# A change to a kernel

A Trainium2 kernel in raw Bass. Each change is traced through the code before it is run; then its result is given, and at the end why.

## The inputs

From the reference program:

~~~python
D_MODEL = 2048
BATCH = 1
SEQ = 512
DEPTH = 1
W_CONV = D_MODEL // 2
CONV_GROUPS = 8
W_MLSTM = D_MODEL - W_CONV
N_HEADS_M = 4
HEAD_DIM_M = W_MLSTM // N_HEADS_M
CONV_WIDTH = 3
CHUNK = 64
D_FF = 5632
LN_EPS = 1e-5
HEAD_NORM_EPS = 1e-6
N_IN = 3 * W_CONV + 4 * W_MLSTM + 2 * N_HEADS_M
kernel_name = "hybrid_shortconv_mlstm_convffn_deepnorm"
_drawn_inputs = setup_inputs
def setup_inputs(seed: int = 0) -> dict:
    key = jax.random.key(seed)
    ks = jax.random.split(key, 16)
    beta = (8 * DEPTH) ** -0.25
    nrm = jax.random.normal
    x = nrm(ks[0], (BATCH, SEQ, D_MODEL), jnp.float32)
    col_scale = jnp.ones((N_IN,), jnp.float32)
    col_scale = col_scale.at[2 * W_CONV:3 * W_CONV].set(beta)
    col_scale = col_scale.at[3 * W_CONV + 2 * W_MLSTM:3 * W_CONV + 3 * W_MLSTM].set(beta)
    w_in = nrm(ks[1], (DEPTH, D_MODEL, N_IN), jnp.float32) * (D_MODEL ** -0.5) * col_scale
    b_i = 0.1 * nrm(ks[2], (DEPTH, N_HEADS_M), jnp.float32)
    b_f = jnp.linspace(3.0, 6.0, N_HEADS_M, dtype=jnp.float32) + 0.1 * nrm(ks[3], (DEPTH, N_HEADS_M), jnp.float32)
    b_gates = jnp.concatenate([b_i, b_f], axis=-1)
    w_sc_conv = nrm(ks[4], (DEPTH, CONV_WIDTH, W_CONV), jnp.float32) * (CONV_WIDTH ** -0.5)
    mh_gain = 1.0 + 0.02 * nrm(ks[5], (DEPTH, W_MLSTM), jnp.float32)
    w_out = nrm(ks[6], (DEPTH, D_MODEL, D_MODEL), jnp.float32) * (D_MODEL ** -0.5) * beta
    ln1_g = 1.0 + 0.02 * nrm(ks[7], (DEPTH, D_MODEL), jnp.float32)
    ln1_b = 0.02 * nrm(ks[8], (DEPTH, D_MODEL), jnp.float32)
    w_up = nrm(ks[9], (DEPTH, D_MODEL, 2 * D_FF), jnp.float32) * (D_MODEL ** -0.5)
    w_ffn_conv = nrm(ks[10], (DEPTH, CONV_WIDTH, 2 * D_FF), jnp.float32) * (CONV_WIDTH ** -0.5)
    b_ffn_conv = 0.02 * nrm(ks[11], (DEPTH, 2 * D_FF), jnp.float32)
    w_down = nrm(ks[12], (DEPTH, D_FF, D_MODEL), jnp.float32) * (D_FF ** -0.5) * beta
    ln2_g = 1.0 + 0.02 * nrm(ks[13], (DEPTH, D_MODEL), jnp.float32)
    ln2_b = 0.02 * nrm(ks[14], (DEPTH, D_MODEL), jnp.float32)
    return {"x": x, "w_in": w_in, "b_gates": b_gates, "w_sc_conv": w_sc_conv,
            "mh_gain": mh_gain, "w_out": w_out, "ln1_g": ln1_g, "ln1_b": ln1_b,
            "w_up": w_up, "w_ffn_conv": w_ffn_conv, "b_ffn_conv": b_ffn_conv,
            "w_down": w_down, "ln2_g": ln2_g, "ln2_b": ln2_b}
def setup_inputs(seed=0):
    import zlib
    import numpy as np
    out = dict(_drawn_inputs(seed))
    spreads = {}
    factors = {'mh_gain': 21.367,
     'ln1_g': 2.709,
     'ln1_b': 2.721,
     'b_ffn_conv': 6.774,
     'ln2_g': 7.7,
     'ln2_b': 7.74}
    for name, (base, spread) in spreads.items():
        noise = np.random.default_rng([zlib.crc32(name.encode()), seed]).standard_normal(out[name].shape)
        drawn = base * np.exp(spread * noise) if base else spread * noise
        out[name] = __import__('jax').numpy.asarray(drawn.astype(out[name].dtype))
    for name, factor in factors.items():
        out[name] = (out[name] * factor).astype(out[name].dtype)
    return out
~~~

## The kernel

This version passes the check below. Parts that the changes do not touch are left out, as marked.

~~~python
from contextlib import ExitStack
import concourse.bass as bass
from concourse import mybir
F32 = mybir.dt.float32
F32R = mybir.dt.float32r
ALU = mybir.AluOpType
ACT = mybir.ActivationFunctionType
P = 128
SEQ, D, W_CONV, W_ML, D_FF = 512, 2048, 1024, 1024, 5632
HEADS = 4
HD = W_ML // HEADS
TW = 2048
KD = D // P
NS = SEQ // P
ALPHA = 2.0 ** 0.25
# ... lines 16 to 18 left out
NF = D_FF // P
GROUPS = NF - 1
ORDER = ("P1", "P2", "P6", "P5", "P7", "P3", "P4")
NP = len(ORDER)
N_UP = NP * GROUPS
AHEAD = 2
CHUNK_PAIRS = [4, 4, 4, 4, 4, 2]
CHUNKS = len(CHUNK_PAIRS)
SLOT0 = [NP * sum(CHUNK_PAIRS[:c]) for c in range(CHUNKS + 1)]
# ... lines 28 to 34 stand in the diff
TAIL_PARTS = [(0, 0, TAIL[0]), (1, 0, TAIL[1]), (2, 0, TAIL[2]), (3, 0, 896), (3, 896, TAIL[3])]
PIECES = 8
# ... lines 37 to 43 left out
N_MIX = len(MIX)
N_OUT = 2 * KD
OUT0 = N_MIX
FF0 = N_MIX + N_OUT
# ... lines 48 to 64 left out
        for _ in range(SECOND[half][k // 2]):
# ... lines 66 to 80 left out
KB = 1024
XB = 16512
WR = XB + 112 * KB
RR = WR + 60 * KB
SM = RR + 32 * KB
def build(nc, x_t, x_rows, w_mix, w_out, w_up, w_down, b_gates, conv_w, gain, ln1_cols, ffn_conv,
          ln1_rows, ln2_rows, ident_in, head_rows_in, causal_in, out):
    ctx = ExitStack()
    with ctx:
        def at(name, shape, offset, dt=F32):
            return nc.alloc_sbuf_tensor_at(name, shape, dt, offset=offset)
        def sem(name):
            return ctx.enter_context(nc.semaphore(name))
        ident = at("ident", [P, P], SM)
        causal = at("causal", [P, P], SM + 512)
        fc = at("fc", [P, 2 * NF * 4], SM + 1024)
# ... lines 97 to 127 left out
        xb = at("xb", [P, NP, 2, 8, 256], XB, F32R)
# ... lines 129 to 134 left out
        t3raw = at("t3raw", [P, 8, 256], XB + 72 * KB)
        t4raw = at("t4raw", [P, 8, 256], RR)
        unit = [at("unit_even", [P, 5, 1024], WR + 24 * KB), at("unit_odd", [P, 5, 1024], WR)]
# ... lines 138 to 141 left out
        hid = [at(f"hid{i}", [P, 2, SEQ], RR + (16 + 4 * i) * KB) for i in range(2)]
        yy = at("yy", [P, 2, SEQ], RR + 24 * KB)
        prod = [at(f"prod{i}", [P, SEQ], RR + (28 + 2 * i) * KB) for i in range(2)]
# ... lines 145 to 153 stand in the diff
        hy = at("hy", [P, 4, 256], WR + 8 * KB)
        hb12 = at("hb12", [P, 4, 256], WR + 12 * KB)
        hb21 = at("hb21", [P, 4, 256], WR + 16 * KB)
        hb22 = at("hb22", [P, 4, 256], RR + 12 * KB)
        hc = [at("hc0", [P, 2, 4, 256], RR, F32R), at("hc1", [P, 2, 4, 256], WR, F32R)]
        dslot_hi = slot_hi + [at("dslot_hi3", [P, 1024], RR + 16 * KB, F32R), at("dslot_hi4", [P, 1024], RR + 24 * KB, F32R)]
        dslot_lo = slot_lo + [at("dslot_lo3", [P, 1024], RR + 20 * KB, F32R), at("dslot_lo4", [P, 1024], RR + 28 * KB, F32R)]
        ln_rows = at("ln_rows", [P, 2, D], XB + 32 * KB)
        ps = ctx.enter_context(nc.psum_tensor("ps", [P, 8, 512], F32))
        zn_dram = nc.dram_tensor("zn_dram", (NS, P, D), F32).ap()
        res_dram = nc.dram_tensor("res_dram", (NS, P, D), F32).ap()
        h_dram = nc.dram_tensor("h_dram", (NF, P, SEQ), F32).ap()
        g_x0, g_x1 = (stream[0:HEADS, g:g + 768] for g in (G_X0, G_X1))
# ... lines 167 to 179 left out
        ln2_in = sem("ln2_in")
        x_hi, x_lo = sem("x_hi"), sem("x_lo")
        tile_hi, tile_lo, tile_done = sem("tile_hi"), sem("tile_lo"), sem("tile_done")
# ... lines 183 to 196 left out
        x1_turned, x1_full_act, x1_full_dve = sem("x1_turned"), sem("x1_full_act"), sem("x1_full_dve")
        x1_h, x1_lo_pool, x1_lo_dve = sem("x1_h"), sem("x1_lo_pool"), sem("x1_lo_dve")
# ... lines 199 to 207 stand in the diff
        silu_done, prod_ready = sem("silu_done"), sem("prod_ready")
# ... lines 209 to 219 stand in the diff
        added = sem("added")
        tail_bias, tail_normed, tail_step = sem("tail_bias"), sem("tail_normed"), sem("tail_step")
# ... lines 222 to 243 left out
        def unit_of(n):
            return n // NP + 1, n % NP
        def loads_before(m):
            return (m - 1) // 2
        def up_bank(m, i):
            return (2 if m % 2 else 5) + {"P2": 1, "P5": 2, "P3": 2}.get(ORDER[i], 0)
        def down_slots():
            return [(c, i, p) for c in range(CHUNKS) for i in range(NP) for p in range(CHUNK_PAIRS[c])]
# ... lines 252 to 257 stand in the diff
            for lag in (1, 2):
                eng.wait_ge(step, count + lag)
                last = eng.scalar_tensor_tensor(dst[:, lag:SEQ], src[:, 0:SEQ - lag], pars[2 - lag],
                                                dst[:, lag:SEQ], ALU.mult, ALU.add)
# ... lines 262 to 265 left out
        def _(sp):
            def load(src, n, s):
# ... lines 268 to 297 left out
            load(w_up[0], FF0, FF0)
            load(w_up[1], FF0 + 1, FF0 + 1)
# ... lines 300 to 316 stand in the diff
            def load_residual(r):
                half, c = r // NS, r % NS
                at_cols = slice(1024 * half, 1024 * half + 1024)
                if r:
                    sp.wait_ge(res_out, 16 * r)
                if c == 0:
                    for j in range(2):
                        sp.dma_start(res_gb[:, j, :], ln1_rows[j, at_cols].partition_broadcast(P)).then_inc(res_gb_in, 16)
                sp.wait_ge(zn_out[c], 16)
                sp.dma_start(res_z[:, :], zn_dram[c, :, at_cols]).then_inc(res_z_in, 16)
            def store_residual(r):
# ... lines 328 to 350 stand in the diff
                for i in range(2):
                    sp.wait_ge(h_out[i], 16 * ((t + pairs + 1 - i) // 2))
                sp.dma_start(dst[:, 0:pairs, :],
                             h_dram[t:t + pairs, :, 256 * (b % 2):256 * (b % 2) + 256].rearrange("k p t -> p k t")
                             ).then_inc(hb_in[b], 16)
            store_hidden(GROUPS - 2)
            sp.wait_ge(up_lo, NP * (GROUPS - 1))
            load_block(0, A11, da11)
# ... lines 359 to 365 stand in the diff
            sp.wait_ge(up_lo, N_UP)
            load_hidden(0, 2, hb21)
            load_hidden(0, 1, hb12)
            for half in range(2):
                sp.wait_ge(up_done, N_UP - NP + 5 + half)
                sp.dma_start(acc[:, 2 * half:2 * half + 2, :],
# ... lines 372 to 396 stand in the diff
            for n, (f, a, b) in enumerate(TAIL_PARTS):
                c = FIN[f]
                if f == NS - 1 and b == TAIL[f]:
                    sp.wait_ge(out_pool, NS)
                    sp.dma_start(out[c * P:(c + 1) * P, b:D], acc[:, c, b:D]).then_inc(stored, 16)
                sp.wait_ge(out_dve, n + 1)
                sp.dma_start(out[c * P:(c + 1) * P, a:b], acc[:, c, a:b]).then_inc(stored, 16)
                if f < NS - 1:
                    sp.wait_ge(out_pool, f + 1)
                    sp.dma_start(out[c * P:(c + 1) * P, b:D], acc[:, c, b:D]).then_inc(stored, 16)
            sp.wait_ge(stored, 16 * (len(TAIL_PARTS) + NS))
        @block.gpsimd
        def _(pool):
# ... lines 410 to 414 left out
            for dst, src in ((ident[:, :], ident_in), (causal[:, :], causal_in), (bg[:, :], b_gates),
                             (head_rows[:, :, :], head_rows_in), (cw[:, :, :], conv_w), (gain_c[:, :], gain),
                             (ln1_c[:, :, :], ln1_cols), (fc[:, :], ffn_conv)):
                pool.dma_start(dst, src).then_inc(consts_in, 16)
# ... lines 419 to 421 left out
            pool.dma_start(rows[:, 2:4, :], x_rows[2:4].rearrange("c p n -> p c n")).then_inc(res_in[1], 16)
            for m in [*range(KD), *range(KD, 2 * KD, 2)]:
# ... lines 424 to 475 stand in the diff
                if c:
                    pool.wait_ge(hc_lo, NP * c)
                pool.tensor_tensor(hy[:, 0:g, :], hb12[:, 0:g, :], hb11[:, 0:g, :], ALU.subtract).then_inc(t1_down, 1)
            def down_t2(c, g):
                pool.wait_ge(hb_in[3], 16 * (c + 1))
                pool.wait_ge(t1_down, c + 1)
                pool.wait_ge(hc_lo, NP * c + 1)
                pool.tensor_tensor(hb11[:, 0:g, :], hb22[:, 0:g, :], hy[:, 0:g, :], ALU.subtract).then_inc(t2_down, 1)
            def down_t3(c, g):
                pool.wait_ge(hb_in[3], 16 * (c + 1))
                pool.wait_ge(t1_down, c + 1)
                pool.tensor_tensor(hb12[:, 0:g, :], hb22[:, 0:g, :], hb12[:, 0:g, :], ALU.subtract).then_inc(t3_down, 1)
            def down_t4(c, g):
                pool.wait_ge(hb_in[2], 16 * (c + 1))
# ... lines 490 to 517 stand in the diff
                pool.wait_ge(tail_normed, f + 1)
                pool.tensor_tensor(part, part, ln_rows[:, 0, TAIL[f]:D], ALU.mult).then_inc(tail_step, 1)
                pool.wait_ge(tail_step, f + 1)
                pool.tensor_tensor(part, part, ln_rows[:, 1, TAIL[f]:D], ALU.add).then_inc(out_pool, 1)
        @block.scalar
        def _(act):
            def split(n, s, third):
                act.wait_ge(raw_in[s % RAW], third * 16 + (16 if s % RAW else 0))
                if not (isinstance(n, int) and n < SPLIT):
                    act.wait_ge(tile_done, n - SPLIT + 1)
                act.activation(w_hi[:, s % SPLIT, :], raw[:, s % RAW, :], ACT.Copy).then_inc(tile_hi, 1)
# ... lines 529 to 636 left out
            def x1_full_piece(m):
# ... lines 638 to 641 left out
                act.activation(x1_piece(m), ps[:, x1_bank(m), m % 2 * 256:m % 2 * 256 + 256], ACT.Identity,
                               bias=ln1_c[:, 1, m % KD:m % KD + 1], scale=ln1_c[:, 0, m % KD:m % KD + 1]).then_inc(x1_full_act, 1)
# ... lines 644 to 660 left out
            def up_split(n):
                m, i = unit_of(n)
                if n >= 3:
# ... lines 664 to 675 stand in the diff
                if k == 0:
                    act.wait_ge(t_raw, 1)
# ... lines 678 to 680 left out
                if k == 2:
                    act.wait_ge(t_raw, 4)
# ... lines 683 to 689 stand in the diff
                if i == 0:
                    if g >= 2:
                        act.wait_ge(up_conv, 4 * (g - 1))
                    elif g == 0:
                        act.wait_ge(zn_out[2], 16)
                t, half = {"P1": (0, 0), "P6": (0, 1), "P5": (1, 1), "P4": (1, 0)}[ORDER[i]]
                act.wait_ge(up_done, n + 1)
                act.activation(hid[g % 2][:, t, 256 * half:256 * half + 256], ps[:, up_bank(m, i), 0:256],
                               ACT.Copy).then_inc(hid_act, 1)
            def first_tap(m, t):
                g = m - 1
                c = (2 * m + t) * 4
# ... lines 702 to 715 stand in the diff
            t_split(2)
            up_split(1)
            t_split(3)
            silu(0)
            for n in range(N_UP):
                m, i = unit_of(n)
                if n and ORDER[(n - 1) % NP] in ("P1", "P6", "P5", "P4"):
                    hid_copy(n - 1)
                if n + AHEAD < N_UP:
# ... lines 725 to 731 stand in the diff
                what = ORDER[i]
                if s < 3:
                    act.wait_ge(up_done, N_UP - 2 + s)
                elif s == 3:
                    act.wait_ge(up_conv, 4 * GROUPS)
                elif s == 4:
                    for k in range(2):
                        act.wait_ge(h_out[k], 16 * (NF // 2))
# ... lines 740 to 752 stand in the diff
                if k == 0:
                    act.wait_ge(res_out, 16 * PIECES)
                elif k == 1:
                    act.wait_ge(up_lo, N_UP)
                else:
                    act.wait_ge(down_done, slot_no(c, i - 1, 0) if i else SLOT0[c] - CHUNK_PAIRS[c - 1])
                    act.wait_ge(down_done, slot_no(c, i, 0) - (CHUNK_PAIRS[c] if i else CHUNK_PAIRS[c - 1]))
                if what in ("P1", "P2", "P3"):
                    act.wait_ge(hb_in[{"P1": 0, "P2": 2, "P3": 3}[what]], 16 * (c + 1))
# ... lines 762 to 768 stand in the diff
            first_tap(GROUPS, 0)
            first_tap(GROUPS, 1)
            for s in range(1, DOWN_AHEAD):
                down_split(s)
                if s == 1:
                    silu(GROUPS)
            for s in range(N_DOWN):
                c, i, p = DOWN[s]
                if p == 0:
                    k = NP * c + i + 1
# ... lines 779 to 782 left out
            for f, c in enumerate(FIN):
# ... lines 784 to 786 left out
                act.activation(part, part, ACT.Identity, bias=nbias[:, c:c + 1],
                               scale=rstd[:, c:c + 1]).then_inc(tail_normed, 1)
        @block.vector
        def _(dve):
            def split(n, s):
                dve.wait_ge(tile_hi, n + 1)
                if isinstance(n, int) and n == GATES:
                    both, src = (w[:, slot, :].rearrange("p (k n) -> p k n", k=KD)[:, :, P // 2:P]
# ... lines 795 to 807 left out
            def doubling(first, last, op, count):
                for s in range(first, last):
                    src, dst = (g_x0, g_x1) if s % 2 == 0 else (g_x1, g_x0)
# ... lines 811 to 1039 left out
            for k in range(KD + 2):
# ... lines 1041 to 1044 left out
                if k < KD and not full_on_act(m):
                    dve.wait_ge(x1_turned, m // 2 + 1)
                    dve.tensor_scalar(x1_piece(m), ps[:, x1_bank(m), m % 2 * 256:m % 2 * 256 + 256], ln1_c[:, 0, k:k + 1],
                                      ln1_c[:, 1, k:k + 1], ALU.mult, ALU.add).then_inc(x1_full_dve, 1)
                if k >= 2 and k % 2:
                    dve.wait_ge(x1_h, m - 1)
                    dve.tensor_tensor(x1_part(m - 2, 1), x1_piece(m - 2), x1_part(m - 2, 0).bitcast(F32),
                                      ALU.subtract).then_inc(x1_lo_dve, 1)
            def up_lo_part(n):
                m, i = unit_of(n)
                dve.wait_ge(up_hi, n + 1)
                dve.tensor_tensor(slot_lo[(n + 2) % 3][:, :], unit[m % 2][:, BLOCK[ORDER[i]], :],
                                  slot_hi[(n + 2) % 3][:, :].bitcast(F32), ALU.subtract).then_inc(up_lo, 1)
# ... lines 1058 to 1065 stand in the diff
                t, half, copies = {"P2": (0, 0, 1), "P7": (1, 1, 3), "P3": (0, 1, 2)}[ORDER[i]]
                x = hid[g % 2][:, t, 256 * half:256 * half + 256]
                dve.wait_ge(up_done, n + 1)
                dve.wait_ge(hid_act, 4 * g + copies)
                dve.tensor_tensor(x, x, ps[:, up_bank(m, i), 0:256], ALU.add).then_inc(hid_dve, 1)
            def later_taps(m, t):
                g = m - 1
                c = (2 * m + t) * 4
                dve.wait_ge(tap, 2 * g + t + 1)
                for lag in (1, 2):
                    if lag == 2:
                        dve.wait_ge(up_conv, 4 * g + 2 * t + 1)
                    dve.scalar_tensor_tensor(yy[:, t, lag:SEQ], hid[g % 2][:, t, 0:SEQ - lag], fc[:, c + 2 - lag:c + 3 - lag],
                                             yy[:, t, lag:SEQ], ALU.mult, ALU.add).then_inc(up_conv, 1)
# ... lines 1080 to 1096 left out
            dve.tensor_tensor(t4raw[:, :, :], x1b21[:, :, :], t2raw[:, :, :], ALU.subtract).then_inc(t_raw, 1)
            up_lo_part(0)
# ... lines 1099 to 1101 left out
            up_lo_part(1)
            t_lo_part(3)
            for c in range(2, NS):
                dve.wait_ge(zn_out[c], 16)
# ... lines 1106 to 1126 stand in the diff
            def hid_lo_part(c, i):
# ... lines 1128 to 1139 stand in the diff
                row, bank = 2 * th + u, (0 if k % 2 else 4) + 2 * u
                x = acc[:, row, 1024 * fd:1024 * fd + 1024]
                if k == NP * CHUNKS - 1:
                    dve.wait_ge(half_done, u + 1)
                else:
                    dve.wait_ge(down_done, slot_no(c, i, 0) + CHUNK_PAIRS[c])
                if k < 5:
# ... lines 1147 to 1153 stand in the diff
            def out_var(f, steps):
                c = FIN[f]
                dve.wait_ge(ln_step, 16 + steps)
                dve.bn_aggr(mv[:, c, :], bstat[:, c, :, :].rearrange("p a b -> p (a b)")).then_inc(ln_var, 1)
            def finish(f):
# ... lines 1159 to 1162 left out
                dve.scalar_tensor_tensor(nbias[:, c:c + 1], mv[:, c, 0:1], -1.0, rstd[:, c:c + 1], ALU.mult,
                                         ALU.mult).then_inc(tail_bias, 1)
                dve.wait_ge(ln2_in, 32)
                for n in [n for n, part in enumerate(TAIL_PARTS) if part[0] == f]:
                    _, a, b = TAIL_PARTS[n]
                    part = acc[:, c, a:b]
                    dve.scalar_tensor_tensor(part, part, mv[:, c, 0:1], ln_rows[:, 0, a:b], ALU.subtract,
                                             ALU.mult).then_inc(gained, 1)
                    dve.wait_ge(gained, n + 1)
                    dve.scalar_tensor_tensor(part, part, rstd[:, c:c + 1], ln_rows[:, 1, a:b], ALU.mult,
                                             ALU.add).then_inc(out_dve, 1)
            hid_lo_part(0, 0)
            down_lo_part(0)
            later_taps(GROUPS, 0)
            later_taps(GROUPS, 1)
# ... lines 1178 to 1185 stand in the diff
                c, i, p = DOWN[s]
                k = NP * c + i
                if p == 0 and k < last_k:
# ... lines 1189 to 1194 stand in the diff
                    if c == CHUNKS - 1 and ORDER[i - 1] in ("P2", "P7", "P3") and i:
                        dve.wait_ge(added, 2 * (k - 1) + p + 1)
                        out_stats(2 * th + p, fd)
# ... lines 1198 to 1201 left out
            dve.wait_ge(added, 2 * last_k + 1)
# ... lines 1203 to 1212 left out
        def _(pe):
# ... lines 1214 to 1224 left out
            def bank(b):
# ... lines 1226 to 1310 left out
            for n in range(CONV_LOOP0):
# ... lines 1312 to 1321 left out
                elif kind[0] == "qk":
                    _, h, j = kind
# ... lines 1324 to 1397 left out
            def up_product(n):
                m, i = unit_of(n)
                g, what = m - 1, ORDER[i]
# ... lines 1401 to 1427 left out
            def down_product(s):
                c, i, p = DOWN[s]
                what, g, k = ORDER[i], CHUNK_PAIRS[c], NP * c + i
# ... lines 1431 to 1442 left out
            def down_half(s, u):
                c, i, p = DOWN[s]
                what, g, k = ORDER[i], CHUNK_PAIRS[c], NP * c + i
# ... lines 1446 to 1472 left out
def kernel(**inputs):
# ... lines 1474 to 1483 left out
    at = {"b": 0, "c": W_CONV, "h": 2 * W_CONV, "q": 3 * W_CONV, "k": 3 * W_CONV + W_ML,
          "v": 3 * W_CONV + 2 * W_ML, "o": 3 * W_CONV + 3 * W_ML, "g": 3 * W_CONV + 4 * W_ML}
# ... lines 1486 to 1493 left out
        elif kind[0] in ("v", "o"):
# ... lines 1495 to 1501 left out
    w_up = a["w_up"][0].reshape(KD, P, 2, nf, P).transpose(3, 2, 1, 0, 4).reshape(2 * nf, P, TW)
# ... lines 1503 to 1505 left out
    w_down = np.stack([wd[tiles, :, cols].transpose(1, 0, 2).reshape(P, nf // 2 * 1024)
# ... lines 1507 to 1529 left out
    for name, shape in _SHAPES:
        given[name] = np.ascontiguousarray(arrays[name])
        assert given[name].shape == shape, name
        args.append(nc.dram_tensor(name, shape, F32, kind="ExternalInput").ap())
# ... lines 1534 to 1537 left out
~~~

## The check

Each version is built for the chip and then run in the instruction-level simulator with its race detector on. The run must end, and the outputs must be finite and agree with the reference within bounds. A version can fail by a data race, a semaphore race, a deadlock, NaN or inf, wrong values, a read of memory that it has not written, or a refusal by the build. The simulator fills memory that was never written with NaN and refuses most reads of bytes that still belong to an earlier tile.

## Change 1, to the kernel above

~~~diff
--- before.py
+++ after.py
@@ -28,7 +28,9 @@
 N_DOWN = SLOT0[CHUNKS]
 DOWN_SLOTS, DOWN_AHEAD = 5, 4
 A11, A12, A21, A22, AX = range(5)
-BLOCK = {"P1": A11, "P2": A12, "P6": A11, "P5": AX, "P7": A21, "P3": AX, "P4": A22}
+BLOCK = {"P1": A11, "P2": A12, "P6": AX, "P5": A21, "P7": A11, "P3": A12, "P4": A22}
+NEGATED = ("P6", "P5", "P4")
+FREED = [(A21, 3), (A11, 4), (A12, 5), (A22, 6)]
 TARGET = {"P1": (0, 0), "P2": (0, 0), "P6": (1, 0), "P5": (1, 1), "P7": (1, 1), "P3": (1, 0), "P4": (0, 1)}
 FIN = [2, 3, 0, 1]
 TAIL = [896, 960, 1152, 1536]
@@ -145,9 +147,9 @@
         res_gb = at("res_gb", [P, 2, 1024], RR)
         res_z = at("res_z", [P, 1024], RR + 12 * KB)
         da11 = at("da11", [P, 4, 1024], WR + 24 * KB)
-        da12 = at("da12", [P, 4, 1024], XB)
-        da21 = at("da21", [P, 4, 1024], XB + 16 * KB)
-        da22 = [at("da22a", [P, 4, 1024], XB + 32 * KB), at("da22b", [P, 4, 1024], XB + 96 * KB)]
+        da12 = at("da12", [P, 4, 1024], XB + 16 * KB)
+        da21 = at("da21", [P, 4, 1024], XB)
+        da22 = at("da22", [P, 4, 1024], XB + 32 * KB)
         dx = at("dx", [P, 4, 1024], XB + 48 * KB)
         acc = at("acc", [P, NS, D], XB + 64 * KB)
         hb11 = at("hb11", [P, 4, 256], WR + 40 * KB)
@@ -199,9 +201,10 @@
         rstd_step = sem("rstd_step")
         zn_out = [sem(f"zn_out{c}") for c in range(NS)]
         t_raw, t_hi, t_lo = sem("t_raw"), sem("t_hi"), sem("t_lo")
-        val_in = [sem(f"val_in{i}") for i in range(2)]
-        gate_in = [sem(f"gate_in{i}") for i in range(2)]
-        s1_up, s2_up, s3_up, s4_up = sem("s1_up"), sem("s2_up"), sem("s3_up"), sem("s4_up")
+        block_in = [[sem(f"block_in{b}_{i}") for i in range(2)] for b in range(4)]
+        s1_up = [sem(f"s1_up{i}") for i in range(2)]
+        s3_up = [sem(f"s3_up{i}") for i in range(2)]
+        s2_up, s4_up = sem("s2_up"), sem("s4_up")
         up_hi, up_lo, up_done = sem("up_hi"), sem("up_lo"), sem("up_done")
         hid_act, hid_dve = sem("hid_act"), sem("hid_dve")
         ff_step, tap, up_conv = sem("ff_step"), sem("tap"), sem("up_conv")
@@ -209,11 +212,12 @@
         h_out = [sem(f"h_out{i}") for i in range(2)]
         res_gb_in, res_z_in, res_scaled = sem("res_gb_in"), sem("res_z_in"), sem("res_scaled")
         res_mult, res_done, res_out = sem("res_mult"), sem("res_done"), sem("res_out")
-        da_in = [sem(f"da_in{i}") for i in range(3)]
-        da22_in = [sem(f"da22_in{i}") for i in range(2)]
+        da_in = [sem(f"da_in{i}") for i in range(4)]
         hb_in = [sem(f"hb_in{i}") for i in range(4)]
         acc_in = [sem(f"acc_in{i}") for i in range(2)]
-        s1_down, s2_down, s3_down, s4_down = sem("s1_down"), sem("s2_down"), sem("s3_down"), sem("s4_down")
+        s1_down = [sem(f"s1_down{i}") for i in range(2)]
+        s3_down = [sem(f"s3_down{i}") for i in range(2)]
+        s2_down, s4_down = sem("s2_down"), sem("s4_down")
         t1_down, t2_down, t3_down, t4_down = sem("t1_down"), sem("t2_down"), sem("t3_down"), sem("t4_down")
         hc_hi, hc_lo = sem("hc_hi"), sem("hc_lo")
         down_hi, down_lo, down_done, half_done = sem("down_hi"), sem("down_lo"), sem("down_done"), sem("half_done")
@@ -252,6 +256,18 @@
         def slot_no(c, i, p):
             return SLOT0[c] + i * CHUNK_PAIRS[c] + p
         DOWN = down_slots()
+        def sums_after(s):
+            c, i, p = DOWN[s]
+            g = CHUNK_PAIRS[c]
+            todo = []
+            if i == 0 and p == g - 1:
+                todo.append(("S2", c, g - 1))
+            if i in (1, 2, 3) and p == g - 1:
+                todo += [("S4", c, a) for a in {1: [0], 2: [1, 2], 3: [3]}[i] if a < g]
+            if i in (5, 6) and p == g - 1 and c + 1 < CHUNKS:
+                last = CHUNK_PAIRS[c + 1] - 1
+                todo += [("S2", c + 1, a) for a in {5: [0, 1], 6: [2]}[i] if a < last]
+            return todo
         block = ctx.enter_context(nc.Block())
         def conv_terms(eng, dst, src, pars, step, count):
             eng.tensor_scalar(dst[:, :], src[:, :], pars[2], pars[3], ALU.mult, ALU.add).then_inc(step, 1)
@@ -300,17 +316,9 @@
             for c in range(2):
                 sp.wait_ge(zn_ready, c + 1)
                 sp.dma_start(zn_dram[c], rows[:, c, :]).then_inc(zn_out[c], 16)
-            def load_unit(m):
-                if m == 1:
-                    sp.wait_ge(tile_lo, FF0 + 2)
-                elif m == 2:
-                    sp.wait_ge(tile_done, FF0 + 2)
-                else:
-                    sp.wait_ge(up_lo, NP * (m - 2))
-                sp.dma_start(unit[m % 2][:, A11:A12 + 1, :],
-                             w_up[2 * m].rearrange("p (b n) -> p b n", b=2)).then_inc(val_in[m % 2], 16)
-                sp.dma_start(unit[m % 2][:, A21:A22 + 1, :],
-                             w_up[2 * m + 1].rearrange("p (b n) -> p b n", b=2)).then_inc(gate_in[m % 2], 16)
+            def load_unit_block(m, b):
+                sp.dma_start(unit[m % 2][:, b, :], w_up[2 * m + b // 2][:, 1024 * (b % 2):1024 * (b % 2) + 1024]
+                             ).then_inc(block_in[b][m % 2], 16)
             def store_hidden(t):
                 sp.wait_ge(prod_ready, t + 1)
                 sp.dma_start(h_dram[t], prod[t % 2][:, :]).then_inc(h_out[t % 2], 16)
@@ -328,23 +336,30 @@
                 half, c = r // NS, r % NS
                 sp.wait_ge(res_done, r + 1)
                 sp.dma_start(res_dram[c, :, 1024 * half:1024 * half + 1024], res_z[:, :]).then_inc(res_out, 16)
-            load_unit(1)
+            sp.wait_ge(tile_lo, FF0 + 2)
+            for b, _ in FREED:
+                load_unit_block(1, b)
             for c in range(2, NS):
                 sp.wait_ge(zn_ready, c + 1)
                 sp.dma_start(zn_dram[c], rows[:, c, :]).then_inc(zn_out[c], 16)
-            load_unit(2)
+            sp.wait_ge(tile_done, FF0 + 2)
+            for b, _ in FREED:
+                load_unit_block(2, b)
             for m in range(1, GROUPS - 1):
                 store_hidden(m - 1)
-                load_unit(m + 2)
-                if m >= 3 and m % 2 and (m - 3) // 2 < PIECES:
-                    load_residual((m - 3) // 2)
-                if m >= 4 and m % 2 == 0 and (m - 4) // 2 < PIECES:
-                    store_residual((m - 4) // 2)
+                for b, i in FREED:
+                    sp.wait_ge(up_lo, NP * (m - 1) + i + 1)
+                    if b == A12:
+                        sp.wait_ge(s4_up, m)
+                    load_unit_block(m + 2, b)
+                if m % 4 == 1 and m // 4 < PIECES:
+                    load_residual(m // 4)
+                if m % 4 == 0 and m // 4 - 1 < PIECES:
+                    store_residual(m // 4 - 1)
             def load_block(c, b, dst):
                 pairs = CHUNK_PAIRS[c]
                 at_cols = slice(1024 * sum(CHUNK_PAIRS[:c]), 1024 * sum(CHUNK_PAIRS[:c + 1]))
-                done = da22_in[c % 2] if b == A22 else da_in[b]
-                sp.dma_start(dst[:, 0:pairs, :], w_down[b, :, at_cols].rearrange("p (k n) -> p k n", k=pairs)).then_inc(done, 16)
+                sp.dma_start(dst[:, 0:pairs, :], w_down[b, :, at_cols].rearrange("p (k n) -> p k n", k=pairs)).then_inc(da_in[b], 16)
             def load_hidden(c, b, dst):
                 pairs = CHUNK_PAIRS[c]
                 t = 2 * sum(CHUNK_PAIRS[:c]) + (pairs if b >= 2 else 0)
@@ -359,7 +374,7 @@
             load_hidden(0, 0, hb11)
             sp.wait_ge(res_out, 16 * PIECES)
             load_hidden(0, 3, hb22)
-            for i, (b, dst) in enumerate(((A12, da12), (A21, da21), (A22, da22[0]))):
+            for i, (b, dst) in enumerate(((A21, da21), (A12, da12), (A22, da22))):
                 sp.wait_ge(up_done, N_UP - NP + i + 1)
                 load_block(0, b, dst)
             store_hidden(GROUPS - 1)
@@ -372,25 +387,22 @@
                              res_dram[2 * half:2 * half + 2].rearrange("c p n -> p c n")).then_inc(acc_in[half], 16)
             store_hidden(GROUPS)
             for c in range(CHUNKS - 1):
-                if c == 0:
-                    sp.wait_ge(up_done, N_UP)
-                else:
-                    sp.wait_ge(down_lo, SLOT0[c])
-                load_block(c + 1, A22, da22[(c + 1) % 2])
-                sp.wait_ge(s4_down, sum(CHUNK_PAIRS[:c + 1]))
-                load_block(c + 1, A11, da11)
                 sp.wait_ge(t4_down, c + 1)
                 load_hidden(c + 1, 0, hb11)
-                sp.wait_ge(down_lo, slot_no(c, 5, 0))
+                sp.wait_ge(down_lo, slot_no(c, 4, 0))
                 load_block(c + 1, A21, da21)
                 sp.wait_ge(hc_lo, NP * c + 5)
                 load_hidden(c + 1, 1, hb12)
+                sp.wait_ge(down_lo, slot_no(c, 5, 0))
+                load_block(c + 1, A11, da11)
+                sp.wait_ge(hc_lo, NP * c + 6)
+                load_hidden(c + 1, 3, hb22)
                 sp.wait_ge(down_lo, slot_no(c, 6, 0))
                 load_block(c + 1, A12, da12)
-                sp.wait_ge(hc_lo, NP * c + 6)
-                load_hidden(c + 1, 3, hb22)
                 sp.wait_ge(hc_lo, NP * c + 7)
                 load_hidden(c + 1, 2, hb21)
+                sp.wait_ge(down_lo, SLOT0[c + 1])
+                load_block(c + 1, A22, da22)
             sp.wait_ge(down_lo, SLOT0[CHUNKS - 1])
             for r in range(2):
                 sp.dma_start(ln_rows[:, r, :], ln2_rows[r].partition_broadcast(P)).then_inc(ln2_in, 16)
@@ -424,52 +436,43 @@
                 pool.wait_ge(x1_h, m + 1)
                 pool.tensor_tensor(x1_part(m, 1), x1_piece(m), x1_part(m, 0).bitcast(F32),
                                    ALU.subtract).then_inc(x1_lo_pool, 1)
+            def up_s1(m):
+                pool.wait_ge(block_in[A21][m % 2], 16 * (loads_before(m) + 1))
+                pool.dma_start(unit[m % 2][:, A21, :], w_up[2 * m + 1][:, 1024:2048], accum_op=ALU.add
+                               ).then_inc(s1_up[m % 2], 16)
+            def up_s3(m):
+                pool.wait_ge(up_lo, NP * (m - 1) + 1)
+                pool.wait_ge(s2_up, m)
+                pool.dma_start(unit[m % 2][:, A11, :], w_up[2 * m + 1][:, 0:1024], accum_op=ALU.add
+                               ).then_inc(s3_up[m % 2], 16)
+            def residual(r):
+                if r % NS == 0:
+                    pool.wait_ge(res_gb_in, 32 * (r // NS + 1))
+                    pool.tensor_scalar(res_gb[:, :, :], res_gb[:, :, :], ALPHA, None, ALU.mult).then_inc(res_scaled, 1)
+                    pool.wait_ge(res_scaled, r // NS + 1)
+                pool.wait_ge(res_z_in, 16 * (r + 1))
+                pool.tensor_tensor(res_z[:, :], res_z[:, :], res_gb[:, 0, :], ALU.mult).then_inc(res_mult, 1)
+                pool.wait_ge(res_mult, r + 1)
+                pool.tensor_tensor(res_z[:, :], res_z[:, :], res_gb[:, 1, :], ALU.add).then_inc(res_done, 1)
+            up_s1(1)
             for m in range(1, GROUPS + 1):
-                u = unit[m % 2]
-                pool.wait_ge(gate_in[m % 2], 16 * (loads_before(m) + 1))
-                pool.tensor_tensor(u[:, AX, :], u[:, A21, :], u[:, A22, :], ALU.add).then_inc(s1_up, 1)
-                pool.wait_ge(s1_up, m)
-                pool.wait_ge(val_in[m % 2], 16 * (loads_before(m) + 1))
-                pool.tensor_tensor(u[:, A21, :], u[:, A11, :], u[:, A21, :], ALU.subtract).then_inc(s3_up, 1)
-                pool.wait_ge(s3_up, m)
-                pool.wait_ge(up_lo, NP * (m - 1) + 1)
-                pool.tensor_tensor(u[:, A11, :], u[:, AX, :], u[:, A11, :], ALU.subtract).then_inc(s2_up, 1)
-                pool.wait_ge(s2_up, m)
-                pool.wait_ge(up_lo, NP * (m - 1) + 4)
-                pool.tensor_tensor(u[:, AX, :], u[:, A12, :], u[:, A11, :], ALU.subtract).then_inc(s4_up, 1)
-                r = (m - 4) // 2
-                if m >= 4 and m % 2 == 0 and r < PIECES:
-                    if r % NS == 0:
-                        pool.wait_ge(res_gb_in, 32 * (r // NS + 1))
-                        pool.tensor_scalar(res_gb[:, :, :], res_gb[:, :, :], ALPHA, None, ALU.mult).then_inc(res_scaled, 1)
-                        pool.wait_ge(res_scaled, r // NS + 1)
-                    pool.wait_ge(res_z_in, 16 * (r + 1))
-                    pool.tensor_tensor(res_z[:, :], res_z[:, :], res_gb[:, 0, :], ALU.mult).then_inc(res_mult, 1)
-                    pool.wait_ge(res_mult, r + 1)
-                    pool.tensor_tensor(res_z[:, :], res_z[:, :], res_gb[:, 1, :], ALU.add).then_inc(res_done, 1)
+                up_s3(m)
+                if m < GROUPS:
+                    up_s1(m + 1)
+                if m % 4 == 2 and m // 4 < PIECES:
+                    residual(m // 4)
             def down_s1(c, p):
-                n = sum(CHUNK_PAIRS[:c]) + p
                 if p == 0:
                     pool.wait_ge(da_in[A21], 16 * (c + 1))
-                    pool.wait_ge(da22_in[c % 2], 16 * (c // 2 + 1))
-                    pool.wait_ge(down_lo, SLOT0[c] - CHUNK_PAIRS[c - 1])
-                pool.tensor_tensor(dx[:, p, :], da21[:, p, :], da22[c % 2][:, p, :], ALU.add).then_inc(s1_down, 1)
+                n = sum(CHUNK_PAIRS[:c]) + p
+                pool.dma_start(da21[:, p:p + 2, :], w_down[A22, :, 1024 * n:1024 * n + 2048].rearrange("p (k n) -> p k n", k=2),
+                               accum_op=ALU.add, max_dma_last_dim=4096).then_inc(s1_down[p // 2], 16)
             def down_s3(c, p):
                 n = sum(CHUNK_PAIRS[:c]) + p
-                if p == 0:
-                    pool.wait_ge(da_in[A11], 16 * (c + 1))
-                pool.wait_ge(s1_down, n + 1)
-                pool.tensor_tensor(da21[:, p, :], da11[:, p, :], da21[:, p, :], ALU.subtract).then_inc(s3_down, 1)
-            def down_s2(c, p):
-                n = sum(CHUNK_PAIRS[:c]) + p
-                pool.wait_ge(s3_down, n + 1)
-                pool.wait_ge(down_lo, slot_no(c, 0, p) + 1)
-                pool.tensor_tensor(da11[:, p, :], dx[:, p, :], da11[:, p, :], ALU.subtract).then_inc(s2_down, 1)
-            def down_s4(c, p):
-                n = sum(CHUNK_PAIRS[:c]) + p
-                pool.wait_ge(s2_down, n + 1)
-                pool.wait_ge(down_lo, slot_no(c, 3, p) + 1)
-                pool.tensor_tensor(dx[:, p, :], da12[:, p, :], da11[:, p, :], ALU.subtract).then_inc(s4_down, 1)
+                pool.wait_ge(s2_down, n + 2)
+                pool.wait_ge(down_lo, slot_no(c, 0, p) + 2)
+                pool.dma_start(da11[:, p:p + 2, :], w_down[A21, :, 1024 * n:1024 * n + 2048].rearrange("p (k n) -> p k n", k=2),
+                               accum_op=ALU.add, max_dma_last_dim=4096).then_inc(s3_down[p // 2], 16)
             def down_t1(c, g):
                 for b in range(2):
                     pool.wait_ge(hb_in[b], 16 * (c + 1))
@@ -490,28 +493,19 @@
                 pool.wait_ge(t2_down, c + 1)
                 pool.wait_ge(hc_lo, NP * c + 4)
                 pool.tensor_tensor(hy[:, 0:g, :], hb21[:, 0:g, :], hb11[:, 0:g, :], ALU.subtract).then_inc(t4_down, 1)
+            for p in range(0, CHUNK_PAIRS[0], 2):
+                down_s1(0, p)
             for c in range(CHUNKS):
                 g = CHUNK_PAIRS[c]
-                if c == 0:
-                    down_t1(c, g)
-                    down_t2(c, g)
-                    for p in range(g):
-                        down_s3(c, p)
-                        down_s2(c, p)
-                    down_t3(c, g)
-                else:
-                    for p in range(g):
-                        down_s1(c, p)
-                    for p in range(g):
-                        down_s3(c, p)
-                    down_t1(c, g)
-                    down_t2(c, g)
-                    for p in range(g):
-                        down_s2(c, p)
-                    down_t3(c, g)
-                for p in range(g):
-                    down_s4(c, p)
+                down_t1(c, g)
+                down_t2(c, g)
+                for p in range(0, g, 2):
+                    down_s3(c, p)
+                down_t3(c, g)
                 down_t4(c, g)
+                if c + 1 < CHUNKS:
+                    for p in range(0, CHUNK_PAIRS[c + 1], 2):
+                        down_s1(c + 1, p)
             pool.wait_ge(ln2_in, 32)
             for f, c in enumerate(FIN):
                 part = acc[:, c, TAIL[f]:D]
@@ -664,12 +658,13 @@
                     act.wait_ge(up_done, n - 2)
                 else:
                     act.wait_ge(tile_done, FF0 + 2) if n else act.wait_ge(tile_lo, FF0 + 2)
-                if ORDER[i] in ("P1", "P2"):
-                    act.wait_ge(val_in[m % 2], 16 * (loads_before(m) + 1))
-                elif ORDER[i] == "P4":
-                    act.wait_ge(gate_in[m % 2], 16 * (loads_before(m) + 1))
-                else:
-                    act.wait_ge({"P6": s2_up, "P5": s1_up, "P7": s3_up, "P3": s4_up}[ORDER[i]], m)
+                what, loaded = ORDER[i], 16 * (loads_before(m) + 1)
+                if what in ("P1", "P2", "P4"):
+                    act.wait_ge(block_in[BLOCK[what]][m % 2], loaded)
+                elif what in ("P5", "P7"):
+                    act.wait_ge({"P5": s1_up, "P7": s3_up}[what][m % 2], loaded)
+                else:
+                    act.wait_ge({"P6": s2_up, "P3": s4_up}[what], m)
                 act.activation(slot_hi[(n + 2) % 3][:, :], unit[m % 2][:, BLOCK[ORDER[i]], :], ACT.Copy).then_inc(up_hi, 1)
             def t_split(k):
                 s, src = ((3, t1raw), (2, t2raw), (4, t3raw), (6, t4raw))[k]
@@ -683,7 +678,8 @@
                     act.wait_ge(x1_lo_pool, KD)
                 if k == 3:
                     act.wait_ge(tile_done, FF0 + 2)
-                act.activation(xb[:, s, 0, :, :], src[:, :, :], ACT.Copy).then_inc(t_hi, 1)
+                act.activation(xb[:, s, 0, :, :], src[:, :, :], ACT.Copy,
+                               scale=-1.0 if ORDER[s] in NEGATED else 1.0).then_inc(t_hi, 1)
             def hid_copy(n):
                 m, i = unit_of(n)
                 g = m - 1
@@ -702,14 +698,19 @@
                 act.wait_ge(prod_ready, m)
                 act.wait_ge(hid_act, 4 * g + (4 if t else 2))
                 act.wait_ge(hid_dve, 3 * g + (2 if t else 3))
-                act.activation(yy[:, t, :], hid[g % 2][:, t, :], ACT.Identity, bias=fc[:, c + 3:c + 4],
-                               scale=fc[:, c + 2:c + 3]).then_inc(tap, 1)
+                if t:
+                    act.activation(yy[:, t, :], hid[g % 2][:, t, :], ACT.Copy, scale=fc[:, c + 2:c + 3]).then_inc(tap, 1)
+                else:
+                    act.activation(yy[:, t, :], hid[g % 2][:, t, :], ACT.Identity, bias=fc[:, c + 3:c + 4],
+                                   scale=fc[:, c + 2:c + 3]).then_inc(tap, 1)
             def silu(m):
                 if m:
                     act.wait_ge(up_conv, 4 * m)
+                    c = (2 * m + 1) * 4
+                    act.activation(yy[:, 1, :], yy[:, 1, :], ACT.Silu, bias=fc[:, c + 3:c + 4], scale=-1.0).then_inc(silu_done, 1)
                 else:
                     act.wait_ge(ff_step, 6)
-                act.activation(yy[:, 1, :], yy[:, 1, :], ACT.Silu).then_inc(silu_done, 1)
+                    act.activation(yy[:, 1, :], yy[:, 1, :], ACT.Silu).then_inc(silu_done, 1)
             up_split(0)
             t_split(0)
             t_split(1)
@@ -725,7 +726,7 @@
                     up_split(n + AHEAD)
                 if m > 1 and i < 2:
                     first_tap(m - 1, i)
-                if m > 1 and i == 3:
+                if m > 1 and i == 2:
                     silu(m - 1)
             def down_split(s):
                 c, i, p = DOWN[s]
@@ -740,13 +741,16 @@
                 else:
                     act.wait_ge(down_done, s - DOWN_SLOTS + 1)
                 n = sum(CHUNK_PAIRS[:c]) + p
-                if what in ("P1", "P2") and p == 0:
-                    act.wait_ge(da_in[BLOCK[what]], 16 * (c + 1))
-                elif what == "P4" and p == 0:
-                    act.wait_ge(da22_in[c % 2], 16 * (c // 2 + 1))
-                elif what in ("P6", "P5", "P7", "P3"):
-                    act.wait_ge({"P6": s2_down, "P5": s1_down, "P7": s3_down, "P3": s4_down}[what], n + 1)
-                src = (da11, da12, da21, da22[c % 2], dx)[BLOCK[what]]
+                if what in ("P1", "P2", "P4"):
+                    if p == 0:
+                        act.wait_ge(da_in[BLOCK[what]], 16 * (c + 1))
+                elif what in ("P5", "P7"):
+                    if p % 2 == 0:
+                        act.wait_ge({"P5": s1_down, "P7": s3_down}[what][p // 2],
+                                    16 * sum(CHUNK_PAIRS[a] > p for a in range(c + 1)))
+                else:
+                    act.wait_ge({"P6": s2_down, "P3": s4_down}[what], n + 1)
+                src = (da11, da12, da21, da22, dx)[BLOCK[what]]
                 act.activation(dslot_hi[s % DOWN_SLOTS][:, :], src[:, p, :], ACT.Copy).then_inc(down_hi, 1)
             def hid_split(c, i):
                 what, g, k = ORDER[i], CHUNK_PAIRS[c], NP * c + i
@@ -762,7 +766,8 @@
                 else:
                     act.wait_ge({"P6": t2_down, "P5": t1_down, "P7": t3_down, "P4": t4_down}[what], c + 1)
                 src = {"P1": hb11, "P2": hb21, "P6": hb11, "P5": hy, "P7": hb12, "P3": hb22, "P4": hy}[what]
-                act.activation(hc[k % 2][:, 0, 0:g, :], src[:, 0:g, :], ACT.Copy).then_inc(hc_hi, 1)
+                act.activation(hc[k % 2][:, 0, 0:g, :], src[:, 0:g, :], ACT.Copy,
+                               scale=-1.0 if what in NEGATED else 1.0).then_inc(hc_hi, 1)
             hid_split(0, 0)
             down_split(0)
             hid_copy(N_UP - 1)
@@ -1058,8 +1063,12 @@
             def t_lo_part(k):
                 s, src = ((3, t1raw), (2, t2raw), (4, t3raw), (6, t4raw))[k]
                 dve.wait_ge(t_hi, k + 1)
-                dve.tensor_tensor(xb[:, s, 1, :, :], src[:, :, :], xb[:, s, 0, :, :].bitcast(F32),
-                                  ALU.subtract).then_inc(t_lo, 1)
+                if ORDER[s] in NEGATED:
+                    dve.scalar_tensor_tensor(xb[:, s, 1, :, :], src[:, :, :], -1.0, xb[:, s, 0, :, :].bitcast(F32),
+                                             ALU.mult, ALU.subtract).then_inc(t_lo, 1)
+                else:
+                    dve.tensor_tensor(xb[:, s, 1, :, :], src[:, :, :], xb[:, s, 0, :, :].bitcast(F32),
+                                      ALU.subtract).then_inc(t_lo, 1)
             def hid_add(n):
                 m, i = unit_of(n)
                 g = m - 1
@@ -1106,21 +1115,38 @@
             for t in range(2):
                 pars = [fc[:, 4 * t + r:4 * t + r + 1] for r in range(4)]
                 conv_terms(dve, yy[:, t, :], ps[:, t, :], pars, ff_step, 3 * t).then_inc(ff_step, 1)
+            def up_s2(m):
+                u = unit[m % 2]
+                dve.wait_ge(s1_up[m % 2], 16 * (loads_before(m) + 1))
+                dve.wait_ge(block_in[A11][m % 2], 16 * (loads_before(m) + 1))
+                if m > 2:
+                    dve.wait_ge(s4_up, m - 2)
+                dve.tensor_tensor(u[:, AX, :], u[:, A21, :], u[:, A11, :], ALU.add).then_inc(s2_up, 1)
+            def up_s4(m):
+                u = unit[m % 2]
+                dve.wait_ge(s2_up, m)
+                dve.wait_ge(up_lo, NP * (m - 1) + 2)
+                dve.tensor_tensor(u[:, A12, :], u[:, A12, :], u[:, AX, :], ALU.add).then_inc(s4_up, 1)
+            up_s2(1)
             for n in range(N_UP):
                 m, i = unit_of(n)
+                if n + AHEAD < N_UP:
+                    up_lo_part(n + AHEAD)
                 if n and ORDER[(n - 1) % NP] in ("P2", "P7", "P3"):
                     hid_add(n - 1)
-                if n + AHEAD < N_UP:
-                    up_lo_part(n + AHEAD)
                 if n == 0:
                     gated(0)
-                if m > 1 and i in (1, 2):
-                    later_taps(m - 1, i - 1)
-                if m > 1 and i == 4:
+                if m > 1 and i in (0, 1):
+                    later_taps(m - 1, i)
+                if i == 2:
+                    up_s4(m)
+                if i == 4 and m < GROUPS:
+                    up_s2(m + 1)
+                if m > 1 and i == 3:
                     gated(m - 1)
             def down_lo_part(s):
                 c, i, p = DOWN[s]
-                src = (da11, da12, da21, da22[c % 2], dx)[BLOCK[ORDER[i]]]
+                src = (da11, da12, da21, da22, dx)[BLOCK[ORDER[i]]]
                 dve.wait_ge(down_hi, s + 1)
                 dve.tensor_tensor(dslot_lo[s % DOWN_SLOTS][:, :], src[:, p, :], dslot_hi[s % DOWN_SLOTS][:, :].bitcast(F32),
                                   ALU.subtract).then_inc(down_lo, 1)
@@ -1128,12 +1154,27 @@
                 what, g, k = ORDER[i], CHUNK_PAIRS[c], NP * c + i
                 src = {"P1": hb11, "P2": hb21, "P6": hb11, "P5": hy, "P7": hb12, "P3": hb22, "P4": hy}[what]
                 dve.wait_ge(hc_hi, k + 1)
-                dve.tensor_tensor(hc[k % 2][:, 1, 0:g, :], src[:, 0:g, :], hc[k % 2][:, 0, 0:g, :].bitcast(F32),
-                                  ALU.subtract).then_inc(hc_lo, 1)
-            def first_s1(p):
-                dve.wait_ge(da_in[A21], 16)
-                dve.wait_ge(da22_in[0], 16)
-                dve.tensor_tensor(dx[:, p, :], da21[:, p, :], da22[0][:, p, :], ALU.add).then_inc(s1_down, 1)
+                if what in NEGATED:
+                    dve.scalar_tensor_tensor(hc[k % 2][:, 1, 0:g, :], src[:, 0:g, :], -1.0,
+                                             hc[k % 2][:, 0, 0:g, :].bitcast(F32), ALU.mult, ALU.subtract).then_inc(hc_lo, 1)
+                else:
+                    dve.tensor_tensor(hc[k % 2][:, 1, 0:g, :], src[:, 0:g, :], hc[k % 2][:, 0, 0:g, :].bitcast(F32),
+                                      ALU.subtract).then_inc(hc_lo, 1)
+            def down_s2(c, p):
+                if p == 0:
+                    dve.wait_ge(da_in[A11], 16 * (c + 1))
+                if p % 2 == 0:
+                    dve.wait_ge(s1_down[p // 2], 16 * sum(CHUNK_PAIRS[a] > p for a in range(c + 1)))
+                if c:
+                    dve.wait_ge(s4_down, sum(CHUNK_PAIRS[:c]))
+                else:
+                    dve.wait_ge(up_done, N_UP - NP + 4)
+                dve.tensor_tensor(dx[:, p, :], da21[:, p, :], da11[:, p, :], ALU.add).then_inc(s2_down, 1)
+            def down_s4(c, p):
+                n = sum(CHUNK_PAIRS[:c]) + p
+                dve.wait_ge(s2_down, n + 1)
+                dve.wait_ge(down_lo, slot_no(c, 1, p) + 1)
+                dve.tensor_tensor(da12[:, p, :], da12[:, p, :], dx[:, p, :], ALU.add).then_inc(s4_down, 1)
             def add_out(k, u):
                 c, i = k // NP, k % NP
                 th, fd = TARGET[ORDER[i]]
@@ -1147,7 +1188,8 @@
                     dve.wait_ge(acc_in[th], 16)
                 if k:
                     dve.wait_ge(added, 2 * (k - 1) + u + 1)
-                dve.tensor_tensor(x, x, ps[:, bank:bank + 2, :].rearrange("p b n -> p (b n)"), ALU.add).then_inc(added, 1)
+                dve.tensor_tensor(x, x, ps[:, bank:bank + 2, :].rearrange("p b n -> p (b n)"),
+                                  ALU.subtract if fd else ALU.add).then_inc(added, 1)
             def out_stats(row, fd):
                 for q in (2 * fd, 2 * fd + 1):
                     dve.bn_stats(bstat[:, row, q, :], acc[:, row, 512 * q:512 * q + 512]).then_inc(ln_step, 1)
@@ -1178,8 +1220,8 @@
             down_lo_part(1)
             gated(GROUPS)
             down_lo_part(2)
-            for p in range(CHUNK_PAIRS[0]):
-                first_s1(p)
+            for p in range(CHUNK_PAIRS[0] - 1):
+                down_s2(0, p)
             down_lo_part(3)
             last_k = NP * CHUNKS - 1
             for s in range(N_DOWN):
@@ -1189,6 +1231,8 @@
                     hid_lo_part((k + 1) // NP, (k + 1) % NP)
                 if s + DOWN_AHEAD < N_DOWN:
                     down_lo_part(s + DOWN_AHEAD)
+                for what, chunk, pair in sums_after(s):
+                    (down_s2 if what == "S2" else down_s4)(chunk, pair)
                 if p < 2 and k:
                     add_out(k - 1, p)
                     th, fd = TARGET[ORDER[(k - 1) % NP]]
~~~

### Trace

1. The hunks in order.
 - Constants: BLOCK is remapped; NEGATED and FREED are new.
 - SBUF: da12 moves to XB+16K, da21 to XB, and da22 becomes one buffer at XB+32K. The copy at XB+96K is gone.
 - Semaphores: block_in[4][2], and pairs for s1/s3 up and down. da_in grows to 4, and da22_in is gone.
 - sums_after(s) places S2/S4 work on DVE.
 - SP up loads: per block, gated by FREED. Residual pieces now come every fourth m.
 - SP down loads: the order changes, and A22 for c+1 is loaded last.
 - Pool: S1 and S3 become accumulating DMAs.
 - ACT: new waits, scale=-1.0 for NEGATED, and bias moved to Silu for t=1.
 - DVE: negated low parts, up_s2/up_s4, down_s2/down_s4, and a subtract in add_out when fd is 1.

2. Algebra. Old: S1=A21+A22, S3=A11-A21, S2=S1-A11, S4=A12-S2. New: S1=A21+A22, S3=A11+A21, S2=S1+A11, S4=A12+S2. Is this still the same product? Take the lower row as -A21, -A22. Then S3 and S4 match the old ones, while the operands of P5 (S1), P6 (S2) and P4 (A22) come with the opposite sign. `NEGATED = ("P6", "P5", "P4")` flips the other factor. The lower output comes out negated. In the up part, t=1 is taken without bias and then `ACT.Silu, bias=..., scale=-1.0` restores it. In the down part, `ALU.subtract if fd else ALU.add` restores it. P1, P2 and P3 need no flip. The low part is (-src) - hi, which is right for hi = -src rounded. The values close.

3. Up accumulates. up_s1(m) waits `block_in[A21][m % 2]` at 16*(loads_before(m)+1): m=1 gives 16, m=2 gives 16, m=3 gives 32. up_s3(m) waits up_lo >= 7(m-1)+1, so ACT and DVE have finished P1's reads of A11. It also waits s2_up >= m, so S2 has read A11. The Trainium skill's DMA page says an accumulate beside another access of the same bytes needs the earlier semaphore. The load's semaphore is awaited directly for A21, and through up_s2's block_in[A11] wait for A11. Closed.

4. Up reloads. FREED waits up_lo >= 7(m-1)+i+1: A21 at 4 (P5 read), A11 at 5 (P7), A12 at 6 (P3) plus s4_up, A22 at 7 (P4). For m=1 the values are 4, 5, 6, 7; for m=20 they are 137 to 140; for m=41 they are 284 to 287. Each is past the last reader. AX is rewritten by up_s2(m) after s4_up >= m-2, and the P6 read by ACT lies before the DVE low part already issued. Closed.

5. Can the up loop hang? In DVE's unit m, up_lo_part(n+2) runs first. S4 at i=2 needs up_lo 7(m-1)+2, already issued. P3's low part is issued at i=3, after S4. up_s2(m+1) at i=4 needs s1_up, for which Pool waits on s2_up(m), P1's up_lo and a load. P6 of m+1 is split at i=0 of m+1, later. later_taps at i=0,1, Silu at i=2 and gated at i=3 keep their order. No cycle.

6. Residual pieces. load at m=1,5,...,29, Pool at 2,...,30, store at 4,...,32, giving 8 pieces. The first load overwrites RR, where t4raw lay. It follows up_lo >= 7, which is after t_lo_part(3) on DVE, and that low part waited for t_hi. What else lay at RR+12K is in left-out lines, so nothing is claimed about it.

7. Down start. xb has 16 KB per product, so da21 is over slot 0, da12 over slot 1, da22 over slot 2 and dx over slot 3. The three loads wait up_done N_UP-7+1, +2, +3, in the order A21, A12, A22. down_s2(0,p) waits N_UP-7+4 for dx. All four match.

8. Down reloads for chunk c+1. A21 after down_lo >= slot_no(c,4,0) (P5 finished), A11 after slot_no(c,5,0) (P7 finished), A12 after slot_no(c,6,0) (P3 finished), A22 after SLOT0[c+1] (P4 finished). For c=0 these are 16, 20, 24, 28. s1_down[p//2] counts: at chunk 5 with p=0 the wait is 96, and its second semaphore gets no use. S2(1,0) sits after slot 23, where down_lo has been issued up to 27, so SP's waits can be met. S2(1,3) sits after slot 31, before P6's low part of slot 36 is issued at s=32. No cycle.

9. What else lives at XB+32K? `ln_rows = at("ln_rows", [P, 2, D], XB + 32 * KB)` is printed outside the hunks and unchanged. It takes 2*2048*4 = 16384 bytes, XB+32K to XB+48K. `da22 = at("da22", [P, 4, 1024], XB + 32 * KB)` takes the same 16384 bytes. Before, chunk 5 used da22[1] at XB+96K, so XB+32K held chunk 4's A22, free once down_lo reached SLOT0[5].

10. Is the ln_rows load ordered against chunk 5's A22? The last trip, c=4, ends with `sp.wait_ge(down_lo, SLOT0[c + 1])` and `load_block(c + 1, A22, da22)`. SLOT0[5] = 7*20 = 140. The next lines are `sp.wait_ge(down_lo, SLOT0[CHUNKS - 1])`, again 140 and already met, and the two `sp.dma_start(ln_rows[:, r, :], ...)`. Chunk 5 has 2 pairs, so its A22 fills XB+32K to XB+40K. ln_rows row 0 is 8192 bytes over exactly that range. No wait on `da_in[A22]` stands between the two DMA issues. The Trainium skill's DMA page says two DMAs on one queue or engine are not ordered in their writes; only the completion semaphore orders them. So two writes to the same bytes are unordered.

11. The reader side. P4 of chunk 5 is slots 152 and 153. ACT waits `da_in[A22]` at 96 and reads da22[:, p, :]; DVE reads it again in down_lo_part. Neither waits on ln2_in, and SP issues row 0 after down_lo 140 rather than after 154. Those reads race with the ln_rows write too, and could also take gains as weights. This does not depend on any left-out line.

12. Remaining places. acc at XB+64K to XB+96K is clear of the moved buffers. In add_out, one PSUM input per DVE op remains. The accumulating DMAs are issued from Pool, where the Trainium skill's DMA page puts accumulate. Copy with a [P,1] scale in first_tap is a scale operand that an ACTIVATE takes. No build refusal follows from the printed lines.

13. Weighing. The only fault found is the reuse of XB+32K: SP's A22 load for chunk 5 and the ln2 row load write the same 8 KB back to back, with P4's reads also unordered. It is present on every schedule. Wrong values would be a consequence, but the race detector sees the unordered accesses first. The forecast is a data race near the start of the last down chunk.

Verdict before the run: it fails with a data race (chance of passing: 4 in 100).

### Result

The version failed with a data race.

~~~text
RaceCondition: Single-core race (core 0)
WRITE(ln_rows_123) without proper synchronization with prior op WRITE(da22_109) that updates da_in3 to 96, but this WRITE only waited on da_in3 >= 80. Both are SDMA packets (numbered per (queue, engine) ring, over the whole run, in the order their producers registered them): prior is packets on HWDGE queue of SP (qSPDynamicHW) engines 0,1,2,3,4,5,6,7,8,9,10,11,12,13,14,15 (#389 on engine 0); current is packets on HWDGE queue of SP (qSPDynamicHW) engines 0,1,2,3,4,5,6,7,8,9,10,11,12,13,14,15 (#390 on engine 0): same ring (engine 0), but no packet from #389 up to (not including) #390 carries DMB [cut]
Prior Instruction I-1003 :  SP DMACopy wait:S[down_lo]>=140 out=[dt.float32@da22_109_set:[[4096, 128], [1, 2048]]] in=[dt.float32@w_down_set+8671232:[[22528, 128], [1, 2048]]] queue=qSPDynamicHW mode=Copy oob_is_err=True cce_op=AluOpType.bypass single_packet=False ant_dge_precooked=True  update:S[da_in3]+=16
Current Instruction I-1005 :  SP DMACopy wait:S[down_lo]>=140 out=[dt.float32@ln_rows_123_set:[[4096, 128], [1, 2048]]] in=[dt.float32@ln2_rows_set:[[0, 128], [1, 2048]]] queue=qSPDynamicHW mode=Copy oob_is_err=True cce_op=AluOpType.bypass single_packet=False ant_dge_precooked=True  update:S[ln2_in]+=16
~~~

## Trying a fix

Step 10 found it: the message's da_in3 96 against 80 is chunk 5's A22 load, with ln_rows written over it. A repair supplies separate bytes, XB+96K, vacated by da22b. Step 8 missed a deadlock: slot 141 runs down_lo_part(145) before S2(5,1), which slot 145's split awaits.

~~~diff
--- before.py
+++ after.py
@@ -161,5 +161,5 @@
         dslot_hi = slot_hi + [at("dslot_hi3", [P, 1024], RR + 16 * KB, F32R), at("dslot_hi4", [P, 1024], RR + 24 * KB, F32R)]
         dslot_lo = slot_lo + [at("dslot_lo3", [P, 1024], RR + 20 * KB, F32R), at("dslot_lo4", [P, 1024], RR + 28 * KB, F32R)]
-        ln_rows = at("ln_rows", [P, 2, D], XB + 32 * KB)
+        ln_rows = at("ln_rows", [P, 2, D], XB + 96 * KB)
         ps = ctx.enter_context(nc.psum_tensor("ps", [P, 8, 512], F32))
         zn_dram = nc.dram_tensor("zn_dram", (NS, P, D), F32).ap()
@@ -261,10 +261,10 @@
             g = CHUNK_PAIRS[c]
             todo = []
-            if i == 0 and p == g - 1:
+            if i == 0 and p == g - 1 and g > 2:
                 todo.append(("S2", c, g - 1))
             if i in (1, 2, 3) and p == g - 1:
                 todo += [("S4", c, a) for a in {1: [0], 2: [1, 2], 3: [3]}[i] if a < g]
             if i in (5, 6) and p == g - 1 and c + 1 < CHUNKS:
-                last = CHUNK_PAIRS[c + 1] - 1
+                last = max(CHUNK_PAIRS[c + 1] - 1, 2)
                 todo += [("S2", c + 1, a) for a in {5: [0, 1], 6: [2]}[i] if a < last]
             return todo
~~~

ln_rows now ends at XB+112K, where WR begins, and down_lo 140 follows ACT's wait for up_done N_UP, so xb is finished there. S2(5,1) moves beside S2(5,0) at slot 135; s2_down reaches 22 before P6's split, and four-pair chunks keep their order. The same S1 and A11 arrivals serve both pairs. The remaining risk is a left-out tail buffer at XB+96K or a fault in chunk 5 not yet reached. Chance of passing: 85 in 100.

The patched version passed the check.

The run confirms that the patched version passes the check; it was not run on a chip. `ln_rows` at XB+96K cures the race: the row loads and chunk 5's A22 no longer share bytes. It keeps the early prefetch and the single `da22`, and gives up 16 KB that the change had freed. No run tested the two `sums_after` edits alone, so the deadlock rests on the code. A wait for `down_lo` >= `SLOT0[CHUNKS]` before the row loads was another place.

## Why change 1 failed

The rule is on the Trainium skill's DMA page: two DMAs on one queue and engine are not ordered in their writes; the completion semaphore orders them. Before the change, `da22b` kept chunk 5's A22 out of these bytes.

P4's reads have no order against the row load either, so once the deadlock is mended a chip may use gains as weights. As the change stands, DVE and ACT stop at slot 145, before P4's slots 152 and 153, so a chip would hang first.

The second fault's rule: an engine must not wait, directly or through another engine, for work placed behind that wait in its own queue.

The trace in hindsight. The forecast was right, and step 10 decided it.

Step 8 is false: "No cycle." For the placement of S2 it tested chunk 1, not chunk 5, whose 2 pairs put S2(5,1) after slot 141. There DVE's low part waits `down_hi` >= 146, and ACT's slot 145 waits `s2_down` >= 22, which stands behind it on DVE. The deadlock was not run; the race came first. Step 13, "The only fault found", misses it, and the P4 reads of step 11 and the wrong values of step 13 are not reached until it is mended. In the patched version `last` is 2 there, so S2(5,1) follows P3 of chunk 4.

Step 6 left RR+12K open for left-out lines; the pass settles it, and bears out step 12's reading that the build refuses nothing, for the check only.

To carry over. When two alternating buffers become one, test every later tenant of its bytes on the last chunk, including loads whose wait covers only older reads. When work is placed by pair count, run the shortest chunk against the look-ahead by hand.
